# A change to a kernel

A Trainium2 kernel in raw Bass. Each change is traced through the code before it is run; then its result is given, and at the end why.

## The inputs

From the reference program:

~~~python
D_MODEL = 1024
BATCH = 1
SEQ = 512
DEPTH = 2
HEAD_DIM = 64
N_Q_HEADS = 8
N_KV_HEADS = 2
GQA_GROUP = N_Q_HEADS // N_KV_HEADS
WINDOW = 128
ROPE_THETA = 10000.0
RET_HEADS = 4
RET_QK_DIM = 128
RET_V_DIM = 2 * RET_QK_DIM
RET_CHUNK = 128
RET_THETA = 10000.0
D_FF = 4 * D_MODEL
EPS = 1e-6
ATT_Q = N_Q_HEADS * HEAD_DIM
ATT_KV = N_KV_HEADS * HEAD_DIM
RET_QK = RET_HEADS * RET_QK_DIM
RET_V = RET_HEADS * RET_V_DIM
SPLIT_SIZES = (ATT_Q, ATT_KV, ATT_KV, RET_QK, RET_QK, RET_V, RET_V, D_MODEL, D_MODEL)
W_IN = sum(SPLIT_SIZES)
SPLIT_POINTS = tuple(int(v) for v in np.cumsum(SPLIT_SIZES)[:-1])
CHUNK = 64
Q_BLOCK = 128
ATT_HEADS = 8
ATT_HEAD_DIM = 64
IDX_HEADS = 8
IDX_DIM = 64
TOPK_MAX = 256
ROPE_THETA_2 = 500000.0
ROPE_FRACTION_DIV = 4
GLA_HEADS = 4
GLA_DK = 128
GLA_DV = 256
GLA_GATE_RANK = 16
GLA_TAU = 16.0
D_FF_2 = 2816
CONV_WIDTH = 3
LN_EPS = 1e-5
DN_ALPHA = (2.0 * DEPTH) ** 0.25
DN_BETA = (8.0 * DEPTH) ** -0.25
IDXQ_WIDTH = IDX_HEADS * IDX_DIM
def setup_inputs(seed=0):
    out = dict(first_inputs(seed))
    for name, value in second_inputs(seed + 1).items():
        if name != "x":
            out[name + "_2"] = value
    return out
def setup_inputs(seed=0):
    import zlib
    import numpy as np
    out = dict(_drawn_inputs(seed))
    spreads = {}
    factors = {'sinks': 6.766,
     'gla_b_gate_2': 4.4,
     'gla_norm_g_2': 8.0,
     'b_mix_out_2': 2.699,
     'conv_b_2': 6.002}
    for name, (base, spread) in spreads.items():
        noise = np.random.default_rng([zlib.crc32(name.encode()), seed]).standard_normal(out[name].shape)
        drawn = base * np.exp(spread * noise) if base else spread * noise
        out[name] = __import__('jax').numpy.asarray(drawn.astype(out[name].dtype))
    for name, factor in factors.items():
        out[name] = (out[name] * factor).astype(out[name].dtype)
    return out
~~~

## The kernel

This version passes the check below. Parts that the changes do not touch are left out, as marked.

~~~python
from contextlib import ExitStack
import numpy as np
import concourse.bass as bass
from concourse import mybir
F32 = mybir.dt.float32
F32R = mybir.dt.float32r
I32 = mybir.dt.int32
ALU = mybir.AluOpType
ACT = mybir.ActivationFunctionType
AX = mybir.AxisListType.X
P = 128
D = 1024
S = 512
# ... lines 14 to 21 left out
HD = 64
# ... lines 23 to 109 left out
def _constants():
# ... lines 111 to 115 left out
    half = HD // 2
# ... lines 117 to 134 left out
    inv = np.power(f(10000.0), -np.arange(half, dtype=f) / f(half)).astype(f)
    dim = np.tile(ROPE_ORDER, 2)
    ang = (pos[None, :] * inv[dim % half][:, None]).astype(f).astype(np.float64)
    sign = np.where(dim < half, -1.0, 1.0)[:, None]
# ... lines 139 to 151 left out
    def after(self, *names, own=True):
        need = {}
        for name in names:
            if name is None or (name not in self.marks and not self.marks.get("complete")):
                continue
            who, n = self.marks[name]
            need[who] = max(need.get(who, 0), n)
        if own:
            need[self.name] = self.n
        for who, n in need.items():
            if n > 0:
                self.eng.wait_ge(self.sems[who], n)
# ... lines 164 to 168 left out
def program(nc, stream, x_in, consts_in, rot_in, vec_in, wgate_in, pos_in, out, marks):
    ctx = ExitStack()
    with ctx:
# ... lines 172 to 194 left out
        PS = ctx.enter_context(nc.psum_tensor("ps", [P, 8, S], F32))
# ... lines 196 to 200 left out
        sems = dict(pe=sem("pe_done"), act=sem("act_done"), dve=sem("dve_done"), const=const_loaded,
                    up_full=up_full, down_full=down_full, down_added=down_added, x0=x_loaded[0], x1=x_loaded[1], x2=x_loaded[2],
                    x3=x_loaded[3])
# ... lines 204 to 217 left out
        def at_a(l):
            n = NPA * l
            return dict(q=n, kv=n + 1, rq=n + 3, rk=n + 5, ga=n + 7, rv0=n + 11, wa=n + 12, rv=n + 13, gb=n + 21, wb=n + 25,
# ... lines 221 to 244 left out
                sp.wait_ge(sems["act"], marks.get(("b", DEPTH - 1, "ln2_x", k), ("act", 1))[1])
                sp.dma_start(out.rearrange("(k p) s -> p k s", p=P)[:, k, :], X[:, k, :]).then_inc(stored, 16)
            sp.wait_ge(stored, 16 * KD)
        @block.gpsimd
        def _(pool):
            pool.sem_inc(lo_ready, 2)
            def low_half(first, i, j):
                c = first + j
                for o in range(0, PANEL, S):
                    if o % (2 * S) == 0:
                        pool.wait_ge(hi_ready, 4 * i + 2 * c + o // (2 * S) + 1)
                    ins = nc.gpsimd.tensor_tensor(low(c)[:, o:o + S], RAW[:, c % 2, o:o + S], high(c)[:, o:o + S].bitcast(F32),
                                                  ALU.subtract)
                ins.then_inc(lo_ready, 1)
            first = 0
            for end in sorted(c for c, p in own_place.items() if p == 0) + [NPANELS]:
                if end > first:
                    with pool.Fori(0, (end - first) // 2) as i:
                        low_half(first, i, 0)
                        low_half(first, i, 1)
                for c in range(end - (end - first) % 2, min(end + 2, NPANELS)):
                    low_half(c, 0, 0)
                first = end + 2
        def bases(t, l):
            if t == "a":
                return 4 * FF1_GROUPS * l, 8 * FF1_GROUPS * l, 4 * FF1_GROUPS * l
            g1, g2 = FF1_GROUPS * DEPTH, FF2_GROUPS * l
            return 4 * (g1 + g2), 8 * (g1 + g2), 4 * g1 + 2 * g2
        def tiles_b(i):
            return ((8, 9), (10, 11), (12,), (0, 1), (2, 3), (4, 5), (6, 7))[i]
        def dots_behind(j):
            return ((0, 1), (2,), (3, 4), (5,), (6, 7), (8,), (9, 10), (11,))[j]
        def mask_b(b):
            if b == 3:
                return YSCR[:, KD, :]
            o = 18 * S + (0, 128, 384)[b]
            return AR[:, :, :].rearrange("p a s -> p (a s)")[:, o:o + (b + 1) * P]
        def pairs_a(l):
            out = []
            for i in range(16):
                n, j = i // 4, i % 4
                k0, nk = max(n - 1, 0), min(n + 1, 2)
                out.append(dict(nk=nk * P, q=AR[:, j, n * P:(n + 1) * P], k=AR[:, 4, k0 * P:(k0 + nk) * P],
                                v=lambda kb, k0=k0: AR[:, 5, (k0 + kb) * P:(k0 + kb + 1) * P],
                                mask=CT[:, 1796 - nk * P:1796], sink=2 * j,
                                ready=[("a", l, "v_read"), ("a", l, "roped", 4)],
                                o=AR[:, 14 + j, n * P:(n + 1) * P]))
            return out
        def pairs_b(l):
            out = []
            for i in range(16):
                b, j = i // 4, i % 4
                out.append(dict(nk=(b + 1) * P, q=AR[:, j, b * P:(b + 1) * P], k=AR[:, 4 + j, 0:(b + 1) * P],
                                v=lambda kb, j=j: AR[:, 14 + kb, 2 * j * 64:(2 * j + 2) * 64],
                                mask=mask_b(b), sink=None,
                                ready=[("b", l, "roped", 7)] + [("read", "b", l, "av", p, m) for p in range(2) for m in range(2)],
                                o=AR[:, 8 + j, b * P:(b + 1) * P]))
            return out
        def dots_kept(i, nk):
            return TMP[:, 2 * (i % 2):2 * (i % 2) + 2, 0:nk]
        def probs(i, nk):
            return YSCR[:, KD + 2:KD + 4, 0:nk] if i % 3 == 2 else TMP[:, 2 * (i % 3):2 * (i % 3) + 2, 0:nk]
        def probs_t(i, nk):
            a = 4 + 2 * (i % 2)
            return YSCR[:, a:a + 2, 0:nk]
        def pieces(t):
            return [2] * 14 + [1] * 3 if t == "a" else [2] + [1] * 16
        def rounds(i):
            return (3 if i < 10 else 2) if i < 11 else 0
        def tiles_in(t, i):
            return sum(pieces(t)[:i + 2]) // 2 - sum(pieces(t)[:i + 1]) // 2
        def run(work, n=1):
            for _ in range(n):
                next(work, None)
        def next_rot(l, t):
            return {("a", DEPTH - 1): 0}.get((t, l), l + 1 if t == "b" and l + 1 < DEPTH else None)
        def values_a(h):
            return AR[:, 14 + 2 * (h % 2):16 + 2 * (h % 2), :] if h else YSCR[:, KD + 4:KD + 6, :]
        def rg_unit(h, e):
            return AR[:, (6 + 4 * e if h % 2 else e), :]
# ... lines 325 to 331 stand in the diff
        def squares_added(which):
            return 7 if which == "ln1" else 6
        def square_of(which, k):
            return YSCR[:, KD + k, :] if which == "ln1" else AR[:, KD + k, :] if k < 4 else YSCR[:, k, :]
        def up_panel(ff, g, per):
            return ff if isinstance(g, int) and g == 0 else ff + 2 + per * (g - 1)
        def down_panel(ff, g, per, groups):
            if isinstance(g, int) and g == groups - 1:
                return ff + 2 + per * (groups - 1)
            return ff + 4 + per * g
        @block.tensor
        def _(pe):
            T = Steps(pe, "pe", sems["pe"], marks, sems)
            pe.sem_inc(down_full, CREDIT)
            bank_reader = [None] * 8
            tile = [0]
            ring = [4]
            def next_bank(name):
                b = tile[0] % ring[0]
                tile[0] += 1
                marks[("bank",) + name] = b
                return b
            def split_products(ps, k, last, wh, wl, xh, xl):
                pe.matmul(ps, wh, xh, start=(k == 0), stop=False)
                pe.matmul(ps, wh, xl, start=False, stop=False)
                return pe.matmul(ps, wl, xh, start=False, stop=last)
            def high_products(ps, k, wh, wl, xh):
                pe.matmul(ps, wh, xh, start=(k == 0), stop=False)
                pe.matmul(ps, wl, xh, start=False, stop=False)
            def gemm_tiles(n, kt, ms, xh, xl, ready, name, halves=False):
                s = n % 2
                pe.wait_ge(lo_ready, n + 3)
                for m in range(ms):
                    b = next_bank(name(m))
                    T.after(bank_reader[b], own=False)
                    for k in range(kt):
                        if m == 0:
                            T.after(ready(k), own=False)
                        if halves and k == kt // 2:
                            yield
                        c = (k * ms + m) * P
                        mm = split_products(PS[:, b, :], k, k == kt - 1, WH[:, s, c:c + P], WL[:, s, c:c + P],
                                            xh[:, k, :], xl[:, k, :])
                    T.done(mm, *name(m))
                    bank_reader[b] = ("read",) + name(m)
                    if m == ms - 1:
                        marks[("panel", n)] = marks[name(m)]
                    yield
            def gemm(*args):
                for _ in gemm_tiles(*args):
                    pass
            def gemm_first(n, kt, ms, xh, xl, ready, name, read=None, high_ready=None):
                s = n % 2
                pe.wait_ge(lo_ready, n + 3)
                banks = [next_bank(name(m)) for m in range(ms)]
                for b in banks:
                    T.after(bank_reader[b], own=False)
                for k in range(kt):
                    T.after((high_ready or ready)(k), own=False)
                    for m in range(ms):
                        c = (k * ms + m) * P
                        high_products(PS[:, banks[m], :], k, WH[:, s, c:c + P], WL[:, s, c:c + P], xh[:, k, :])
                    T.after(ready(k), own=False)
                    for m in range(ms):
                        c = (k * ms + m) * P
                        mm = pe.matmul(PS[:, banks[m], :], WH[:, s, c:c + P], xl[:, k, :], start=False, stop=(k == kt - 1))
                        if k == kt - 1:
                            T.done(mm, *name(m))
                            bank_reader[banks[m]] = ("read",) + name(m)
                        elif read and m == ms - 1:
                            T.done(mm, *read(k))
                marks[("panel", n)] = marks[name(ms - 1)]
            def gemm_tok(*args):
                for _ in tok_tiles(*args):
                    pass
            def tok_tiles(n, ready, name, halves=False):
                s = n % 2
                pe.wait_ge(lo_ready, n + 3)
                for t in range(NB):
                    if t % 2 == 0:
# ... lines 412 to 554 left out
            def ffn(l, t, ff, groups, kt, base_t, base_d, base_h, h_ready, behind_panel=None, behind_tile=None):
# ... lines 556 to 668 left out
                for g in range(2 * trips, groups):
# ... lines 670 to 673 left out
                    elif g == groups - 2:
# ... lines 675 to 692 left out
            for l in range(DEPTH):
# ... lines 694 to 699 left out
                gemm(w["kv"], KD, 2, XH, XL, h_ready, lambda m: (t, l, "q", 4 + m))
# ... lines 701 to 736 left out
                for h in range(RET_HEADS):
# ... lines 738 to 750 left out
                    T.after((t, l, "kz", h), ("read", t, l, "rv", h, 0), ("read", t, l, "rv", h, 1),
                            (t, l, "state", h - 1, 3) if h else (t, l, "pt_read", 15), own=False)
# ... lines 753 to 755 left out
                    T.done(mm, t, l, "kv", h)
                    run(fill, 2 if h + 1 < RET_HEADS else 1)
                    T.after((t, l, "rs_decayed", h), (t, l, "qx", h), (t, l, "state", h, 3), own=False)
# ... lines 759 to 772 left out
                bank_reader[6] = bank_reader[7] = (t, l, "state", 3, 3)
# ... lines 774 to 782 left out
            for l in range(DEPTH):
# ... lines 784 to 796 left out
                def dots(i):
                    b, j, bank = 1 + i // 4, i % 4, 4 + 2 * (i % 2)
                    T.after((t, l, "dots_read", i - 2) if i >= 2 else (t, l, "roped", 12), (t, l, "iw_read"),
                            bank_reader[7], own=False)
                    for v in range(2):
                        h = slice(64 * v, 64 * v + 64)
                        mm = pe.matmul(PS[:, bank + v, 0:(b + 1) * P], AR[h, 8 + j, b * P:(b + 1) * P],
                                       AR[h, 12, 0:(b + 1) * P], start=True, stop=True)
                    T.done(mm, t, l, "dots", i)
                for i in range(3, 7):
                    work = gemm_tiles(w["iq"] + i, KD, 2, XH, XL, h_ready, lambda m: (t, l, "q", tiles_b(i)[m]))
                    for j in tiles_b(i):
                        run(work)
                        for u in dots_behind(j):
                            dots(u)
                    run(work)
                bank_reader[4] = bank_reader[5] = (t, l, "dots_read", 10)
                bank_reader[6] = bank_reader[7] = (t, l, "dots_read", 11)
                for _ in tok_pair(w["v"], "av", h_ready, t, l):
                    pass
                for p in range(2):
                    gemm(w["ga"] + p, KD, 2, XH, XL, h_ready, lambda m: (t, l, "ga", 2 * p + m))
                def fillers():
                    for p in range(2, 4):
                        yield from gemm_tiles(w["ga"] + p, KD, 2, XH, XL, h_ready, lambda m: (t, l, "ga", 2 * p + m), True)
                    for p in range(2):
                        yield from gemm_tiles(w["gq"] + p, KD, 2, XH, XL, h_ready, lambda m: (t, l, "gq", 2 * p + m), True)
                    yield from tok_tiles(w["gk"], h_ready, lambda m: (t, l, "gk", 0, m), True)
                attention(pairs_b(l), l, t, fillers())
                T.after((t, l, "glr"), ("w_gate", l), own=False)
                for n in range(NB):
                    T.after((t, l, "s_read", 15) if n < 2 else (t, l, "pt_read", 15), own=False)
                    T.done(pe.matmul(PS[:, 4 + n, :], AR[0:32, 13, n * P:(n + 1) * P], WG[:, :],
                                     start=True, stop=True), t, l, "gate", n)
                for p in range(2):
                    if p:
                        gemm(w["wa"] + p, 4, 4, YH, YL, lambda k: (t, l, "ao_lo", k), lambda m: (t, l, "wa", 4 * p + m))
                    else:
                        gemm_first(w["wa"], 4, 4, YH, YL, lambda k: (t, l, "ao_lo", k), lambda m: (t, l, "wa", m),
                                   high_ready=lambda k: (t, l, "ao_hi", k))
                gemm_tok(w["wa"] + 2, h_ready, lambda m: (t, l, "gk", 1, m))
                def decay(n):
                    T.done(pe.matmul(PS[:, decay_bank(n), :], CT[:, 384:512], AR[:, 8 + n, :], start=True, stop=True),
                           t, l, "decay", n)
                def totals(part):
                    for h in range(2 * part, 2 * part + 2):
                        for n in range(NB):
                            mm = pe.matmul(PS[:, 6, h * 8 + 2 * n:h * 8 + 2 * n + 2], AR[:, 8 + n, h * P:(h + 1) * P],
                                           CT[:, 512:514], start=True, stop=True)
                    T.done(mm, t, l, "totals", part)
                T.after((t, l, "la", 3), own=False)
                for n in range(2):
                    decay(n)
                totals(0)
                decay(2)
                T.after((t, l, "decay_read", 0), own=False)
                decay(3)
                first_values = tok_tiles(w["gv"], h_ready, lambda m: (t, l, "gv", 0, m))
                run(first_values)
                T.after((t, l, "totals_read", 0), own=False)
                totals(1)
                for _ in first_values:
                    pass
                ring[0] = 2
                gates = gate_tiles(l, w, t)
                def fillers():
                    for h in range(GLA_HEADS):
                        if h + 1 < GLA_HEADS:
                            yield from tok_tiles(w["gv"] + 2 * h + 1, h_ready, lambda m: (t, l, "gv", h + 1, m))
                        yield from gemm_tiles(w["gv"] + min(2 * h + 2, 7), KD, 2, XH, XL, h_ready, lambda m: (t, l, "gr", h, m))
                    yield from gates
                def variance(h):
                    column_sums(lambda e: TMP[:, 0, :], 1, 3, lambda e: (t, l, "o_sq_sum", h),
                                [(t, l, "o_ms_read", h - 1) if h else bank_reader[3]], (t, l, "o_ms", h))
                fill = fillers()
                for h in range(GLA_HEADS):
                    v = AR[:, 14 + 2 * (h % 2):16 + 2 * (h % 2), :].rearrange("p a (b e) -> p (a b) e", b=2)
                    if h == 0:
                        run(fill)
                    T.after(("read", t, l, "gv", h, 0), ("read", t, l, "gv", h, 1), (t, l, "totals_read", 1),
# ... lines 877 to 890 stand in the diff
                        for e in range(2):
                            mm = pe.matmul(PS[:, 6 + e, c * 64:(c + 1) * 64],
# ... lines 893 to 901 stand in the diff
                            variance(h - 1)
                run(fill, 2)
                variance(GLA_HEADS - 1)
                bank_reader[3] = (t, l, "o_ms_read", 3)
                bank_reader[2] = bank_reader[4] = bank_reader[5] = (t, l, "state", 3, 7)
                bank_reader[6] = bank_reader[7] = (t, l, "o_out_read", 3)
                mixer_gemms(l, w, t, gates)
                for which in ("ln1", "ln2"):
                    if which == "ln2":
                        ffn(l, t, w["ff"], FF2_GROUPS, 2, *bases(t, l), lambda k: (t, l, "ln1_lo", k))
                    bank = 4 if which == "ln1" else 0
                    layer_sums(t, l, which, bank)
                    if (which, l) != ("ln2", DEPTH - 1):
                        keep_clock(bank + 1, 2)
                    if which == "ln2":
                        tile[0] += -tile[0] % 4
        @block.scalar
        def _(act):
            A = Steps(act, "act", sems["act"], marks, sems)
            def hi(c, k=0, i=0, used=None):
                if not k and c >= NPANELS:
                    return
                s = c % 2
                act.wait_ge(raw_full[s], 16 * (c // 2 + 1) + 8 * k * i)
                if used is not None:
                    act.wait_ge(*used)
                elif c >= 2 and c not in own_place:
                    act.wait_ge(*panel_used(c - 2))
                wh = WH[:, s, :] if k else high(c)
                for o in range(0, PANEL, 2 * S):
                    act.activation(wh[:, o:o + 2 * S], RAW[:, s, o:o + 2 * S], ACT.Copy).then_inc(hi_ready, 1)
            def panel_used(c):
                who, n = marks.get(("panel", c), ("pe", 1))
                return sems[who], n
            def hi_own(t, l, c):
                rot = next_rot(l, t)
                A.after((t, l, "merged_lo", 7), (t, l, "r_lo", 7), None if rot is None else ("b", rot, "rot_tables"))
                hi(c)
            def read(name, dst, func=ACT.Copy, *after, **kw):
                A.after(name, *after)
                A.done(act.activation(dst, bank_of(*name), func, **kw), *(("read",) + name))
            def split_hi(dst, src, after, name, own=True):
                A.after(*after, own=own)
                A.done(act.activation(dst, src, ACT.Copy), *name)
            def squares(src, kt, dst, ready, used, name):
                for k in range(kt):
                    A.after(ready(k), used(k))
                    A.done(act.activation(dst(k), src(k), ACT.Square), *name, k)
                    yield
            def norm_squares(t, l, which, x_ready):
                return squares(lambda k: X[:, k, :], KD, lambda k: TMP[:, k % 2, :], x_ready,
                               lambda k: (t, l, which + "_acc", max(k - 2, 1)) if k >= 2 else None, (t, l, which + "_sq"))
            def root(sums, n, eps, name, after):
                A.after(*after)
                e = 96 if eps == EPS else 97
                A.done(act.activation(TMP[:, 3, :], sums, ACT.Sqrt, scale=1.0 / n, bias=ST[:, e:e + 1]), *name)
            def attention(pairs, l, t, fillers):
                def exponentials(i):
                    U, c, pr = pairs[i], 8 * (i % 2), probs(i, pairs[i]["nk"])
                    A.after((t, l, "negmax", i))
                    for v in range(2):
                        if v:
                            A.after()
                        A.done(act.activation(pr[:, v, :], pr[:, v, :], ACT.Exp, bias=ST[:, c + 2 + v:c + 3 + v],
                                              scale=-1.0, accum_out=ST[:, c + 4 + v:c + 5 + v]), t, l, "exp", i)
                    if U["sink"] is not None:
                        A.after()
                        A.done(act.activation(ST[:, c + 6:c + 8], ST[:, c + 6:c + 8], ACT.Exp), t, l, "exp", i)
                def read_transposes(i):
                    nk = pairs[i]["nk"]
                    A.after((t, l, "pt", i), (t, l, "o", i - 2) if i >= 2 else None)
                    A.done(act.activation(probs_t(i, nk), PS[:, 6:8, 0:nk], ACT.Copy), t, l, "pt_read", i)
                def read_outputs(i):
                    A.after((t, l, "o", i))
                    A.done(act.activation(pairs[i]["o"], PS[:, 2, 0:P], ACT.Copy), t, l, "o_read", i)
                exponentials(0)
                exponentials(1)
                run(fillers, tiles_in(t, -1))
                for i in range(17):
                    if i < 16:
# ... lines 982 to 1035 left out
            def ffn(l, t, ff, groups, kt, base_t, base_d, base_h):
# ... lines 1037 to 1044 left out
                def hi_up(gc, gi, i, p):
# ... lines 1046 to 1048 left out
                    elif downs == 2 or p == 1:
# ... lines 1050 to 1062 left out
                def up(gc, gi, i):
# ... lines 1064 to 1067 left out
                    for p in range(2):
# ... lines 1069 to 1071 left out
                        elif final:
                            hi(down_panel(ff, gc - 1, per, groups))
                        elif not (gi == 0 and gc == 0):
# ... lines 1075 to 1121 left out
                def next_panel(gc, gi, i):
# ... lines 1123 to 1126 left out
                    elif not last:
# ... lines 1128 to 1168 left out
            for l in range(DEPTH):
# ... lines 1170 to 1179 left out
                hi(w["kv"] + 1)
# ... lines 1181 to 1232 left out
                for h in range(RET_HEADS + 1):
                    run(reads)
                    if h < RET_HEADS:
                        A.after((t, l, "rkt", h), (t, l, "kv", h - 1) if h else (t, l, "pt", 15))
# ... lines 1237 to 1278 left out
            for l in range(DEPTH):
# ... lines 1280 to 1350 left out
                def totals_read(part):
                    c = 16 * part
                    A.after((t, l, "totals", part))
                    A.done(act.activation(ST[:, 64 + c:80 + c], PS[:, 6, c:c + 16], ACT.Exp), t, l, "totals_read", part)
                decay_read(0)
                decay_read(1)
                totals_read(0)
# ... lines 1358 to 1389 left out
                totals_read(1)
# ... lines 1391 to 1454 left out
        def _(dve):
# ... lines 1456 to 1580 left out
            def mixer_gemms(l, t):
# ... lines 1582 to 1603 left out
                for m in range(8):
# ... lines 1605 to 1608 left out
                    elif 2 <= m < 7:
# ... lines 1610 to 1618 left out
            def ffn(l, t, groups, kt, base_t, base_d, base_h, adding):
# ... lines 1620 to 1699 left out
                for g in range(2 * trips, groups):
# ... lines 1701 to 1704 left out
                    elif g == groups - 2:
# ... lines 1706 to 1709 left out
            for l in range(DEPTH):
# ... lines 1711 to 1733 left out
                for h in range(RET_HEADS + 1):
# ... lines 1735 to 1753 left out
                    if h < RET_HEADS:
                        g_chunk = float(np.exp(np.log1p(-2.0 ** (-5.0 - h)) * P))
                        flat = AR[:, 4:6, :].rearrange("p a s -> p (a s)")
                        V.after((t, l, "kv", h))
                        V.done(dve.tensor_copy(flat[:, 0:256], PS[:, 6, 0:256]), t, l, "state", h, 1)
                        for c in (1, 2):
                            ps = PS[:, 6, 256:512] if c == 1 else PS[:, 7, 0:256]
                            V.after()
                            V.done(dve.scalar_tensor_tensor(flat[:, 256 * c:256 * c + 256], flat[:, 256 * c - 256:256 * c],
                                                            g_chunk, ps, ALU.mult, ALU.add), t, l, "state", h, c + 1)
                    if h:
                        for e in range(2):
                            i = 2 * (h - 1) + e
                            lo(YL[:, i, :], AR[:, 18 + e, :], YH[:, i, :], [(t, l, "r_hi", i)], (t, l, "r_lo", i))
                mixer_gemms(l, t)
                token_inverse(t, l, "n2")
                ffn(l, t, FF1_GROUPS, 4, *bases(t, l), square_sums(*(("a", l + 1) if l + 1 < DEPTH else ("f", 0)), "n1"))
            norm("f", 0, "n1", VB["g_final"], to_x=True)
            for l in range(DEPTH):
                t = "b"
                V.after("vec2" if l == 0 else "vec3")
                def rope_b(j):
                    rope(AR[:, j, :], SWAP_B, (t, l, "roped", j), [("read", t, l, "q", j), (t, l, "rot_tables")],
                         YSCR[:, KD + 1, :])
                for j in range(8, 13):
                    rope_b(j)
                iw = ST[:, 32:64].rearrange("p (n h) -> p n h", n=NB)
                V.after((t, l, "iw"))
                V.done(dve.tensor_scalar(iw, PS[:, 6, :].rearrange("p (n c) -> p n c", n=NB)[:, :, 96:104], 8 ** -0.5, None,
                                         ALU.mult), t, l, "iw_read")
                V.after()
                V.done(dve.memset(AR[0:32, 13, :], 1.0))
                V.after()
                V.done(dve.tensor_copy(AR[0:16, 13, :], AR[64:80, 18, :]), t, l, "glr")
                V.after()
                m0 = mask_b(0)
                V.done(dve.memset(m0, 0.0))
                V.after()
                V.done(dve.memset(m0[0:64, 64:128], NEG), t, l, "mask", 0)
                def weigh(i):
                    b = 1 + i // 4
                    sc = mask_b(b)
                    for u in (2 * i, 2 * i + 1):
                        h = u % 8
                        src = dots_kept(i, (b + 1) * P)[:, u % 2, :]
                        V.after((t, l, "dots_read", i))
                        wcol = ST[:, 32 + 8 * b + h:33 + 8 * b + h]
                        if h == 0:
                            V.done(dve.tensor_scalar(sc, src, wcol, None, ALU.mult), t, l, "acc", u)
                        else:
                            V.done(dve.scalar_tensor_tensor(sc, src, wcol, sc, ALU.mult, ALU.add), t, l, "acc", u)
                    if i % 4 == 3:
                        V.after()
                        V.done(dve.memset(sc[0:64, b * P + 64:(b + 1) * P], NEG))
                for j in range(8):
                    rope_b(j)
                    for u in dots_behind(j):
                        weigh(u)
                def top_k():
                    for b in range(1, NB):
                        sc, other, best = mask_b(b), AR[:, 12, 0:(b + 1) * P], ST[:, 24:32]
                        for r in range(TOPK // 8):
                            src, dst = (sc, other) if r % 2 == 0 else (other, sc)
                            V.after((t, l, "dots", 11))
                            V.done(dve.max(best, src))
                            yield
                            V.after()
                            V.done(dve.match_replace(dst, best, src, TAKEN))
                            if r == TOPK // 8 - 1:
                                V.after()
                                V.done(dve.tensor_scalar(sc, sc, TAKEN, NEG, ALU.not_equal, ALU.mult), t, l, "mask", b)
                            yield
                selection = top_k()
                run(selection, 4 * (TOPK // 8))
                attention(pairs_b(l), l, t, selection)
                for n in range(NB):
                    V.after((t, l, "soft", n), (t, l, "ao_hi", 3))
                    V.done(dve.scalar_tensor_tensor(AR[:, 8 + n, :], PS[:, 4 + n, :], 0.0, TMP[:, n, :],
                                                    ALU.min, ALU.subtract), t, l, "la", n)
                branch_gate(l, t)
                for n in range(NB):
                    V.after((t, l, "decay_read", n), *[("read", t, l, "gk", p, n // 2) for p in range(2)])
                    V.done(dve.tensor_tensor(AR[:, 4 + n, :], AR[:, 4 + n, :], TMP[:, n, :], ALU.mult), t, l, "kd", n)
                def state(h, c):
                    ps = kv_bank(h, c)
                    new, old = AR[:, 12, (c % 2) * 256:(c % 2) * 256 + 256], AR[:, 12, ((c + 1) % 2) * 256:((c + 1) % 2) * 256 + 256]
                    V.after((t, l, "gkv", h, c | 1), (t, l, "totals_read", 1),
                            (t, l, "g_out", h, c - 2) if c >= 2 else ((t, l, "g_out", h - 1, c + 6) if h else None))
                    if c == 0:
                        V.done(dve.tensor_copy(new, ps), t, l, "state", h, c)
                    else:
                        V.done(dve.scalar_tensor_tensor(new, old, ST[:, 64 + 8 * h + c:65 + 8 * h + c], ps,
                                                        ALU.mult, ALU.add), t, l, "state", h, c)
                def value_mean(h, m):
                    mean = ST[:, 4 * (h % 2) + 2 * m:4 * (h % 2) + 2 * m + 2]
                    V.after((t, l, "gv", h, m), ("read", t, l, "gv", h - 2, m) if h >= 2 else None)
                    V.done(dve.tensor_reduce(mean, bank_of(t, l, "gv", h, m).rearrange("p (c e) -> p c e", c=2), AX, ALU.add))
                    V.after()
                    V.done(dve.tensor_scalar(mean, mean, -1.0 / GLA_DV, None, ALU.mult), t, l, "gv_mean", h, m)
                def gate(h):
                    for e in range(2):
                        g = VB["gla_g"] + 2 * h + e
                        V.after((t, l, "o_sq", h, e))
                        V.done(dve.scalar_tensor_tensor(AR[:, 18 + e, :], AR[:, 18 + e, :], VEC[:, l % 2, g:g + 1],
                                                        TMP[:, 3, :], ALU.mult, ALU.mult))
                        V.after(("read", t, l, "gr", h, e))
                        V.done(dve.tensor_tensor(AR[:, 18 + e, :], AR[:, 18 + e, :], AR[:, 8 + 2 * (h % 2) + e, :], ALU.mult),
                               t, l, "r_gated", h, e)
                value_mean(0, 0)
                value_mean(0, 1)
                value_mean(1, 0)
                for h in range(GLA_HEADS + 1):
                    for c in range(2):
                        if h < GLA_HEADS:
                            state(h, c)
                    if h + 1 < GLA_HEADS:
                        value_mean(h + 1, 1)
                    if h:
                        V.after((t, l, "o_sq", h - 1, 0), (t, l, "o_sq", h - 1, 1))
                        V.done(dve.tensor_tensor(TMP[:, 0, :], TMP[:, 0, :], TMP[:, 1, :], ALU.add), t, l, "o_sq_sum", h - 1)
                    for c in range(2, 4):
                        if h < GLA_HEADS:
                            state(h, c)
                    if h:
                        inverse_root([(t, l, "o_ms_read", h - 1)])
                    if h < GLA_HEADS:
                        state(h, 4)
                        state(h, 5)
                    if h:
                        gate(h - 1)
                    if h < GLA_HEADS:
                        state(h, 6)
                        state(h, 7)
                    if h + 2 < GLA_HEADS:
                        value_mean(h + 2, 0)
                    if h:
                        for e in range(2):
                            i = 2 * (h - 1) + e
                            lo(YL[:, i, :], AR[:, 18 + e, :], YH[:, i, :], [(t, l, "r_hi", i)], (t, l, "r_lo", i))
                mixer_gemms(l, t)
                for which in ("ln1", "ln2"):
                    if which == "ln2":
                        ffn(l, t, FF2_GROUPS, 2, *bases(t, l), iter(()))
                    bank = 4 if which == "ln1" else 0
                    def centre_all(k):
                        V.after((t, l, which + "_mean"), own=False)
                        V.done(dve.tensor_tensor(X[:, k, :], X[:, k, :], PS[:, bank + 2, :], ALU.add), t, l, which + "_centered", k)
                    minus_mean, sums_of_squares = ST[:, 0:NB], ST[:, 100:104]
                    totals = PS[:, bank + 1, 0:NB * OWN_COLUMNS:OWN_COLUMNS]
                    if which == "ln1":
                        b = VB["ln1_b"]
                        V.after()
                        V.done(dve.tensor_scalar(ST[:, 8:16], VEC[:, l % 2, b:b + KD], DN_ALPHA, None, ALU.mult), t, l, "ln1_b")
                    V.after((t, l, which + "_tokens"))
                    V.done(dve.tensor_scalar(minus_mean, totals, -1.0 / D, None, ALU.mult), t, l, which + "_minus_mean")
                    V.after()
                    V.done(dve.tensor_tensor(ST[:, 4:8], minus_mean, totals, ALU.mult))
                    V.after((t, l, which + "_ms"))
                    V.done(dve.tensor_tensor(sums_of_squares, PS[:, bank + 3, 0:S:P], ST[:, 4:8], ALU.add), t, l, which + "_token_ms")
                    token_inverse(t, l, which)
                    centre_all(0)
                    centre_all(1)
                    for k in range(KD + 1):
                        if k < KD:
                            if k > 1:
                                centre_all(k)
                            V.after((t, l, which + "_centered", k), (t, l, which + "_spread"), own=False)
                            g = (VB["ln1_g"] if which == "ln1" else VB["ln2_g"]) + k
                            V.done(dve.scalar_tensor_tensor(X[:, k, :], X[:, k, :], VEC[:, l % 2, g:g + 1],
                                                            PS[:, bank + 3, :], ALU.mult, ALU.mult), t, l, which + "_scaled", k)
# ... lines 1924 to 1957 left out
~~~

## The check

Each version is built for the chip and then run in the instruction-level simulator with its race detector on. The run must end, and the outputs must be finite and agree with the reference within bounds. A version can fail by a data race, a semaphore race, a deadlock, NaN or inf, wrong values, a read of memory that it has not written, or a refusal by the build. The simulator fills memory that was never written with NaN and refuses most reads of bytes that still belong to an earlier tile.

## Change 1, to the kernel above

~~~diff
--- before.py
+++ after.py
@@ -325,7 +325,8 @@
         def bank_of(*name):
             return PS[:, marks.get(("bank",) + name, 0), :]
         def kv_bank(h, c):
-            return PS[:, (4, 5, 2)[(8 * h + c) % 3], 0:256]
+            bank, half = ((4, 5), (2, 4), (5, 2))[(8 * h + c) // 4 % 3][c % 2], c // 2 % 2
+            return PS[:, bank, 256 * half:256 * half + 256]
         def decay_bank(n):
             return (4, 5, 7, 4)[n]
         OWN_COLUMNS = 96
@@ -877,14 +878,15 @@
                             (t, l, "kd", 3), own=False)
                     def kv(c):
                         hp = 64 * (c % 2)
-                        if c % 2 == 0:
-                            T.after((t, l, "state", h, c - 2) if c else ((t, l, "state", h - 1, 6) if h else bank_reader[2]),
-                                    own=False)
+                        if c == 0:
+                            T.after((t, l, "state", h - 1, 6) if h else bank_reader[2], own=False)
+                        elif c == 4:
+                            T.after((t, l, "state", h, 2), own=False)
                         T.done(pe.matmul(kv_bank(h, c),
                                          AR[hp:hp + 64, 4 + c // 2, h * P:(h + 1) * P],
                                          v[hp:hp + 64, c // 2, :], start=True, stop=True), t, l, "gkv", h, c)
-                    kv(0)
-                    kv(1)
+                    for c in range(4):
+                        kv(c)
                     run(fill)
                     for c in range(8):
                         T.after((t, l, "state", h, c), (t, l, "o_out_read", h - 1) if h and c == 0 else None, own=False)
@@ -893,9 +895,9 @@
                                            AR[:, 12, (c % 2) * 256 + e * P:(c % 2) * 256 + (e + 1) * P],
                                            YSCR[:, KD + 4 + h, c * 64:(c + 1) * 64], start=True, stop=True)
                         T.done(mm, t, l, "g_out", h, c)
-                        if c % 2 == 0 and c + 2 < 8:
-                            kv(c + 2)
-                            kv(c + 3)
+                        if c == 2:
+                            for n in range(4, 8):
+                                kv(n)
                         if c % 2 and c < 7:
                             run(fill)
                         if c == 1 and h:
~~~

### Trace

1. Hunks in order.
 - Hunk 1 redefines `kv_bank(h, c)`: the old choice was one of banks 4, 5, 2 by `(8 * h + c) % 3`, columns 0:256. The new one takes a bank pair per group of four c, with columns 0:256 or 256:512 by `c // 2 % 2`.
 - Hunk 2 changes the waits in `kv`: only c == 0 and c == 4 wait on "state". It also issues `kv(0)` to `kv(3)` before the hunk's `run(fill)`.
 - Hunk 3 issues `kv(4)` to `kv(7)` after `g_out` 2 instead of pairs after each even c.
 - The vector-engine function `state` is not touched. It still reads `ps = kv_bank(h, c)` and waits on `("gkv", h, c | 1)`.

2. Bank table by hand, from `((4, 5), (2, 4), (5, 2))[(8 * h + c) // 4 % 3][c % 2]`.
 - h=0, c 0..3: group 0, so 4 lo, 5 lo, 4 hi, 5 hi.
 - h=0, c 4..7: group 1, so 2 lo, 4 lo, 2 hi, 4 hi.
 - h=1: group 2 is 5, 2, 5, 2; group 3 is 4, 5, 4, 5.
 - h=2: group 4 is 2, 4, 2, 4; group 5 is 5, 2, 5, 2.
 - h=3: group 6 is 4, 5, 4, 5; group 7 is 2, 4, 2, 4.
 Each half is 256 fp32, 1 KiB, so two halves fill one 2 KiB bank exactly and no access leaves its bank. The moving operand `v[hp:hp + 64, c // 2, :]` is 256 wide, as before.

3. Does the second `start=True` in a bank destroy the first product? The Trainium skill's PSUM page says the first-matmul flag clears written bits over the bank, not data. Each product is one matmul with start and stop, and nothing accumulates onto it later. The values of the low half survive `kv(2)`.

4. Do different row tiles meet in one bank? `hp = 64 * (c % 2)`: c 0 and 2 use rows 0..63 and share bank 4, while c 1 and 3 use rows 64..127 and share bank 5. Within a group, one bank sees one row tile. Across groups, bank 4 passes from c 0, 2 (rows 0) to c 5, 7 (rows 64), but `kv(4)` onwards comes after `T.after((t, l, "state", h, 2))`, so the matmuls of c 0 and 2 have long been read. No row-tile meeting.

5. Are reused banks free when rewritten?
 - h=0, c=0: bank 4 was last used by decay 0 and 3, bank 5 by decay 1. The wait on `(t, l, "kd", 3)` covers them, since each `kd` waits on `("decay_read", n)` and the vector instructions wait on their own predecessors.
 - h=0, c=4: bank 2 was covered by `bank_reader[2]` at c == 0; bank 4 held c 0 and 2, and `state` 2 is waited on.
 - h=1, c=0: bank 5 held h=0 c 1, 3; bank 2 held c 4, 6; the wait on `("state", h - 1, 6)` covers both.
 - h=1, c=4: bank 4 held h=0 c 5, 7, and PE's own loop waited on `state` 0,7; bank 5 held h=1 c 0, 2, covered by `state` 1,2.
 - h=3, c=4: bank 2 held h=2 c 5, 7, waited on inside h=2's loop; bank 4 held h=3 c 0, 2, covered by `state` 3,2.
 Reuse after reading is sound.

6. Can the longer run deadlock? `kv(4)` waits on `state(h, 2)`, which needs `gkv` 3 and `g_out` 0. Both are issued by PE before that point, and the loop's own `T.after((t, l, "state", h, c)` for c=2 has already waited on it. `state(h, 4)` needs `gkv` 5 and `g_out` 2; `g_out` 2 precedes `kv(4)`. For c=3, `state(h, 3)` needs `g_out` 1. No cycle in the printed lines.

7. Is a bank read while its other half is still being written? Take h=0 on the vector queue: `state(0, 0)` waits on `("gkv", 0, 0 | 1)`, that is `gkv` 1, then runs `tensor_copy(new, ps)` from bank 4 columns 0:256. On PE, `kv(2)` follows `kv(1)` with no wait, because neither `c == 0` nor `c == 4` holds, and it writes bank 4 columns 256:512. The increment of `gkv` 1 precedes `kv(2)`, so nothing makes the read wait for that write; nor does `kv(2)` wait for `state` 0. The columns are disjoint, but the outputs span all 128 partitions, so bank and quadrants are the same. The Trainium skill's PSUM page states that a TensorE write and a VectorE read in one bank × quadrant collide even at disjoint columns: the hardware does not arbitrate, and the error is raised.

8. Could an earlier vector instruction delay `state(0, 0)` past `kv(3)`? Before it comes `value_mean(1, 0)`, waiting on `("gv", 1, 0)`. The body of `tok_tiles` is partly left out, so its yields are not all visible. The second group avoids that doubt. `state(0, 4)` needs `gkv` 5, `g_out` 2 and earlier vector work; the `value_mean(1, 1)` before it concerns `gv` 1,1, a fill step ahead of that group by the same reading. On PE the code
 `for n in range(4, 8): kv(n)`
 puts `kv(6)` directly after `kv(5)`. `state(0, 4)` reads bank 2 low while `kv(6)` writes bank 2 high. `state(0, 5)` also needs only `gkv` 5, and reads bank 4 low against `kv(7)` writing bank 4 high, although its `g_out` 3 wait does come after `kv(7)` on PE's queue, since `g_out` 3 is issued after `kv(4..7)`. So c=5 is ordered by that wait, and c=4 is not: its `("g_out", h, 2)` is issued before `kv(4)`.

9. Does the same hold at c=1 and later heads? `state(0, 1)` needs `gkv` 1 too, reads bank 5 low, and `kv(3)` writes bank 5 high: open. At h=1, `state(1, 0)` needs `gkv` 1,1 and `g_out` 0,6, both before `kv(2)` of h=1, so bank 5 is open again. At h=3, `state(3, 4)` reads bank 2 against `kv(6)` the same way. Under the old layout, c and c+1 lay in different banks and the next pair was issued only after a `state` wait, so `c | 1` sufficed. Four products in two banks leave `c | 1` one pair short. The code elsewhere guards exactly this: `totals(1)` waits on `("totals_read", 0)` though it writes other columns of bank 6.

10. Weighing. The build sees legal operands, no cycle appears, and the column data is disjoint. What is left unordered is PE's writes of `kv(2)`, `kv(3)` and `kv(6)` against vector reads of the same banks, every head, with no wait in either direction. The forecast is a PSUM bank conflict, first expected between `state(0, 0)` on bank 4 and `kv(2)`, reported as a race.

Verdict before the run: it fails with a data race (chance of passing: 5 in 100).

### Result

The version failed with a data race.

~~~text
PsumBankConflict: PSUM bank conflict (core 0): DVE READ(ps) and the earlier PE WRITE(ps) both use PSUM bank 4, partitions 0-31, and nothing orders them: the earlier instruction is PE instruction #8657 and engine DVE is only synchronized with PE instructions through #8656.
Prior Instruction I-9256 :  PE Matmult out=[dt.float32@ps_set+2304:[[4096, 128], [1, 256]]] in=[dt.float32@arena_set+7424:[[14336, 64], [1, 256]], dt.float32@arena_set+2560:[[14336, 64], [1, 128]]] start_tensor_calc=True stop_tensor_calc=True tile_size=(64, 128) tile_position=(0, 0)  update:S[pe_done]++1
Current Instruction I-23343 : DVE TensorCopy wait:S[dve_done]>=879 out=[dt.float32@arena_set+6144:[[14336, 128], [1, 256]]] in=[dt.float32@ps_set+2048:[[4096, 128], [1, 256]]]  update:S[dve_done]++1
~~~

## Trying a fix

Step 7 found this: DVE's `tensor_copy` at `ps_set+2048` is `state(0, 0)`, synchronized through PE #8656, `gkv` 1; #8657, writing `ps_set+2304`, is `kv(2)`. The repair must wait for the group's last product; `c | 3` also closes steps 8 and 9's cases.

~~~diff
--- before.py
+++ after.py
@@ -1840,5 +1840,5 @@
                     ps = kv_bank(h, c)
                     new, old = AR[:, 12, (c % 2) * 256:(c % 2) * 256 + 256], AR[:, 12, ((c + 1) % 2) * 256:((c + 1) % 2) * 256 + 256]
-                    V.after((t, l, "gkv", h, c | 1), (t, l, "totals_read", 1),
+                    V.after((t, l, "gkv", h, c | 3), (t, l, "totals_read", 1),
                             (t, l, "g_out", h, c - 2) if c >= 2 else ((t, l, "g_out", h - 1, c + 6) if h else None))
                     if c == 0:
~~~

Each `state` now waits for `gkv` 3 or 7, so no write of its group follows its read. PE issues `kv(0)` to `kv(3)` before needing `state(h, 0)`, and `kv(7)` needs nothing later than `state(h, 2)`, so no cycle appears. While `state(h, 3)` or `state(h, 7)` is pending, the next group avoids that bank or PE has waited. The remaining risk lies in left-out users of these banks. Chance of passing: 92 in 100.

The patched version passed the check.

The patch cures the fault: every `state` read now follows its bank's other half. "The repair must wait for the group's last product" is too strong. For even c, `kv` c | 2 would be enough, and a wait in `kv` would be another place. Given up is only the allowed overlap of `state(h, 0)` with `kv(3)` and of `state(h, 4)` with `kv(7)`, which lie in different banks; the packed halves and the early issue stay. The run confirms this in the simulator; the patched version was not run on a chip.

## Why change 1 failed

The Trainium skill's PSUM page gives the deciding rule: two engines must be kept apart by bank and quadrant, not by columns. In the passing kernel the three banks rotated, and each later pair followed a `state` wait, so `c | 1` was enough. A run on a chip would go wrong if the two accesses overlap in time: the page measures error 1004 and mostly wrong data for such a read, disjoint columns included.

The trace in hindsight. The forecast was right, and steps 2 and 7 hold. Step 8 says `state(0, 5)` "also needs only `gkv` 5"; it also needs `g_out` 3, as that same sentence goes on to use, so `kv(7)` is ordered before it. Step 8's placing of the `gv` fills rested on the left-out body of `tok_tiles`. The first result settles the doubt there: `value_mean(1, 0)` did not carry the vector engine past `kv(2)`. The further openings named in steps 8 and 9, against `kv(3)` and `kv(6)` and in later heads, were not reported separately; the patched version has none of them.

To carry over. When a change packs two matmul outputs into the same quadrants of one PSUM bank, check that every read of one half by another engine and every matmul into the other are ordered, by a wait in the reader or in the matmul's engine, including the reader's wait that the diff leaves alone; disjoint columns do not help.
